# A change to a kernel

A Trainium2 kernel in raw Bass. Each change is traced through the code before it is run; then its result is given, and at the end why.

## The inputs

From the reference program:

~~~python
D_MODEL = 1024
BATCH = 1
SEQ = 256
DEPTH = 1
D_MIX = D_MODEL
ATT_HEADS = 8
ATT_KV_HEADS = 2
ATT_HEAD_DIM = D_MIX // 16
ATT_WIDTH = ATT_HEADS * ATT_HEAD_DIM
ATT_KV_WIDTH = ATT_KV_HEADS * ATT_HEAD_DIM
WINDOW = 128
MLSTM_HEADS = 4
MLSTM_WIDTH = D_MIX - ATT_WIDTH
MLSTM_HEAD_DIM = MLSTM_WIDTH // MLSTM_HEADS
MLSTM_CHUNK = 64
QK_CONV_WIDTH = 4
IN_COLS = ATT_WIDTH + 2 * ATT_KV_WIDTH + 4 * MLSTM_WIDTH + 2 * MLSTM_HEADS
X_HEADS = 4
X_HEAD_DIM = D_MODEL // X_HEADS
MEM_LEN = 256
D_FF = 2816
FFN_CONV_WIDTH = 3
RMS_EPS = 1e-6
NEG_BIG = -1e30
DEPTH_2 = 2
N_MIXERS = 4
LN_EPS = 1e-5
NEG_INF = -1e30
BIG = 1e9
D_FF_2 = -(-8 * D_MODEL // (3 * 256)) * 256
CONV_WIDTH = 31
NSA_HEAD_DIM = 64
NSA_HEADS = D_MODEL // NSA_HEAD_DIM
NSA_KV_GROUPS = 4
NSA_CMP_BLOCK = 32
NSA_CMP_STRIDE = 16
NSA_SLC_BLOCK = 64
NSA_TOP_N = 16
NSA_LOCAL_BLOCKS = 2
NSA_WINDOW = 512
NSA_Q_CHUNK = 32
ROPE_THETA = 500000.0
ROPE_DIMS = NSA_HEAD_DIM // 4
S5_GROUP = 16
S5_STATE = 64
def setup_inputs(seed=0):
    out = dict(first_inputs(seed))
    for name, value in second_inputs(seed + 1).items():
        if name != "x":
            out[name + "_2"] = value
    return out
def setup_inputs(seed=0):
    import zlib
    import numpy as np
    out = dict(_drawn_inputs(seed))
    spreads = {}
    factors = {'norm_mix_g': 5.297,
     'conv_qk_b': 8.0,
     'attn_sinks': 2.783,
     'norm_xattn_g': 8.0,
     'norm_mem_g': 8.0,
     'norm_ffn_g': 3.213,
     'conv_ffn_b': 4.577,
     'norm_mix_2': 3.796,
     'norm_ffn_2': 3.145,
     'conv_b_in_2': 3.833,
     'conv_ln_g_2': 3.6,
     'conv_ln_b_2': 4.326,
     'nsa_q_gain_2': 8.0,
     'nsa_k_gain_2': 8.0,
     'nsa_cmp_pos_2': 35.148,
     'nsa_cmp_b1_2': 27.48}
    for name, (base, spread) in spreads.items():
        noise = np.random.default_rng([zlib.crc32(name.encode()), seed]).standard_normal(out[name].shape)
        drawn = base * np.exp(spread * noise) if base else spread * noise
        out[name] = jnp.asarray(drawn.astype(out[name].dtype))
    for name, factor in factors.items():
        out[name] = (out[name] * factor).astype(out[name].dtype)
    return out
~~~

## The kernel

This version passes the check below. Parts that the changes do not touch are left out, as marked.

~~~python
from contextlib import ExitStack
import numpy as np
import concourse.bass as bass
from concourse import mybir
F32 = mybir.dt.float32
F32R = mybir.dt.float32r
BF16 = mybir.dt.bfloat16
I32 = mybir.dt.int32
ACT = mybir.ActivationFunctionType
ALU = mybir.AluOpType
AX = mybir.AxisListType
P = 128
D = 1024
T = 256
KT = D // P
NT = T // P
HALF = 64
ATT_HEADS, ATT_KV, ATT_DIM = 8, 2, 64
ATT_W = ATT_HEADS * ATT_DIM
WINDOW = 128
ML_HEADS, ML_DIM = 4, 128
ML_W = ML_HEADS * ML_DIM
QK_TAPS = 4
X_HEADS, X_DIM = 4, 256
FF = 2816
# ... lines 26 to 37 stand in the diff
N_CMP = (T - CMP_BLOCK) // CMP_STRIDE + 1
CMP_W = 16
SLC_BLOCK, TOP_N, NSA_WINDOW = 64, 16, 512
ROPE_THETA, ROPE_HALF = 500000.0, 8
RMS_EPS, LN_EPS = 1e-6, 1e-5
MASKED = -1e30
assert T // SLC_BLOCK <= TOP_N and T <= NSA_WINDOW
PAIR = 2 * P
UNIT = KT * PAIR
GATE_COLS = 32 + ML_HEADS
FT_PART = FT // 2
# ... lines 49 to 53 left out
VECS = [
# ... lines 55 to 57 left out
    ("conv_w_dw", (CONV_TAPS - CONV_PE) * KT), ("conv_b_dw", KT), ("ln_g", KT), ("ln_b", KT),
# ... lines 59 to 66 left out
C32 = [("ident", P), ("ones", P), ("half_cols", 2), ("rotate", P), ("pick", ML_HEADS * P),
       ("cmp_seen", NT * CMP_W), ("inv_freq", 1), ("head_rows", NSA_R), ("ones_d", P)]
# ... lines 69 to 78 left out
WEIGHTS = {
# ... lines 80 to 82 left out
    "conv_in": (KT, PAIR), "conv_out": (KT, PAIR), "nsa_in": (KT, PAIR), "nsa_gates": (KT, 3 * NSA_HEADS),
# ... lines 84 to 86 left out
ORDER = (
# ... lines 88 to 90 left out
    + [("conv_in", i) for i in range(8)] + [("conv_out", i) for i in range(4)]
# ... lines 92 to 96 left out
LINEAR = (
# ... lines 98 to 103 left out
    + [("conv_in", n, "dve") for n in range(8)] + [("conv_out", n, "dve") for n in range(4)]
# ... lines 105 to 112 left out
for _, _, _who in LINEAR:
# ... lines 114 to 149 left out
UNIT_AT, UNIT_RELEASED, UNIT_LOW = unit_tables()
SWA = [(t, g) for t in range(NT) for g in range(ATT_KV)]
# ... lines 152 to 198 left out
    def add(self, instruction):
        self.n += 1
        return instruction.then_inc(self.sem, 1)
def build(nc, dram, out_dram):
    ctx = ExitStack()
    with ctx:
        def sb(name, width, dt=F32, scope=ctx):
            return scope.enter_context(nc.sbuf_tensor(name, [P, width], dt))
        S = {n: ctx.enter_context(nc.semaphore(n)) for n in SIGNALS}
# ... lines 208 to 213 left out
        c32 = sb("c32", C32_N)
# ... lines 215 to 222 left out
        banks = [ctx.enter_context(nc.psum_tensor(f"bank{i}", [P, BANK], F32)) for i in range(8)]
# ... lines 224 to 227 left out
        def vec(name, i=0, n=1):
            return vecs[:, VEC_AT[name] + i:VEC_AT[name] + i + n]
        def const(name):
            table, at = (c32, C32_AT) if name in C32_AT else (c16, C16_AT)
            a, n = at[name]
            return table[:, a:a + n]
# ... lines 234 to 301 left out
        conv, conv_th, conv_spare = (sb(n, w, F32, conf_scope)[:, :] for n, w in
                                     (("conv", KT * T), ("conv_th", 2 * T), ("conv_spare", 2 * T)))
        convt = tiles(conv)
        sb("conv_align", 16, F32, conf_scope)
        conv_act = Operand("conv_act", KT, conf_scope)
# ... lines 307 to 344 left out
        def unit_split(n):
            name, _ = ORDER[n]
            return tuple(unit_view(r, n % SPLIT_SLOTS, name).rearrange("p (k c) -> p k c", k=WEIGHTS[name][0])
                         for r in (high_ring, low_ring))
        def unit_raw(n):
            name, _ = ORDER[n]
# ... lines 351 to 359 left out
        def two(p):
            return slice(2 * p, 2 * p + 2)
# ... lines 362 to 364 left out
        def sync_program(sp):
# ... lines 366 to 388 left out
            sp.dma_start(c32[:, :], dram["c32"]).then_inc(S["consts_in"], 16)
# ... lines 390 to 409 left out
        def tensor_program(pe):
            waited = set()
            def mm(out, lhs, rhs, start, stop):
                return pe.matmul(out, lhs, rhs, start=start, stop=stop, skip_group_check=True)
            def mm3(out, lhs, rhs, start, stop):
                mm(out, lhs[0], rhs[0], start, False)
                mm(out, lhs[0], rhs[1], False, False)
                return mm(out, lhs[1], rhs[0], False, stop)
            def weights(n):
                by_dve, by_pool = UNIT_LOW[n]
                pe.wait_ge(S["weights_lo"], by_dve)
                if shared_with_pool(n):
                    pe.wait_ge(S["weights_lo_pool"], by_pool)
                return unit_split(n)
            def lin_free(name, n):
                before = LINEAR_AT[name, n] - 2
                if before >= 0:
                    who, value = LINEAR_READ[before]
                    pe.wait_ge(S["lin_read_" + who], value)
                return lin_bank(name, n)
# ... lines 430 to 435 left out
            def pair(name, n, unit, acts, ready=None, before=None, runs=None, freed=None):
                bank = lin_free(name, n)
                hi, lo = weights(unit)
                before = before or {}
                if runs is None:
                    runs = [(0, 0, KT), (1, 0, KT)]
                    if n == 0:
                        runs = [(0, 0, KT - 2), (1, 0, KT - 2), (0, KT - 2, KT), (1, KT - 2, KT)]
                first = runs[0]
                for run in runs:
                    c, k0, k1 = run
                    for k in range(k0, k1):
                        if (c, k) in before:
                            before[c, k]()
                        if ready is not None:
                            ready(k)
                        last = c == 1 and k == KT - 1
                        m = mm3(bank[:, c * T:(c + 1) * T], (hi[:, k, c * P:(c + 1) * P], lo[:, k, c * P:(c + 1) * P]),
                                (acts.hi[:, k, :], acts.lo[:, k, :]), k == 0 and (c == 0 or first[2] == KT), k == KT - 1)
                        if last:
                            m.then_inc(S["lin_done"], 1)
                        elif freed is not None and c == 1:
                            m.then_inc(freed, 1)
# ... lines 459 to 465 left out
            def token_tile(name, t, unit, acts, cols, c0=0, before=None):
                bank = lin_free(name, t)
                hi, lo = weights(unit) if t == 0 else unit_split(unit)
# ... lines 469 to 474 left out
                m.then_inc(S["lin_done"], 1)
# ... lines 476 to 549 left out
            def mlstm_scores(hd):
# ... lines 551 to 562 left out
                mm(ex[:, T:wide], const("ident16"), const("causal_t"), False, True).then_inc(S["ml_exponent"], 1)
# ... lines 564 to 567 left out
                mm(qk[:, T:wide], kt_[:, P:T], qt_[:, P:T], True, True).then_inc(S["ml_qk"], 1)
                if hd > 0:
                    pe.wait_ge(S["ml_end_exp"], hd)
                mm(em[:, 0:T], pick, gm_end[G, :], True, True).then_inc(S["ml_end"], 1)
# ... lines 572 to 608 left out
            def cross_values(n):
# ... lines 610 to 616 left out
                for j in range(2):
                    for i in range(2):
                        for kt in range(NT):
                            at = kt * D + (2 * hp + j) * X_DIM + i * P
                            m = mm(bank[:, (2 * j + i) * P:(2 * j + i + 1) * P], vc[:, at:at + P],
                                   pt[:, (2 * kt + j) * P:(2 * kt + j + 1) * P], kt == 0, kt == 1)
                m.then_inc(S["x_valued"], 1)
            def ffn(f, i, s):
# ... lines 625 to 627 left out
                for c2 in range(KT // 2):
                    bank = lin_free(f"down{f}", c2)
                    for c in range(2):
                        for part in range(2):
                            hi, lo = weights(w.down_unit + 4 * c2 + 2 * c + part)
                            for j in range(FT_PART):
# ... lines 634 to 636 left out
                                m = mm3(bank[:, c * T:(c + 1) * T], (hi[:, j, :], lo[:, j, :]),
                                        (w.hidden.hi[:, k, :], w.hidden.lo[:, k, :]), k == 0, k == FT - 1)
                            m.then_inc(S["lin_done" if c == 1 and part == 1 else "half_done"], 1)
            def twice_sums():
                sq = tiles(squares)
                pe.wait_ge(S["twice_gain"], 1)
                for k in range(KT):
                    if k % 2 == 0:
                        pe.wait_ge(S["twice_squared"], k // 2 + 1)
                    for t in range(NT):
                        m = mm(banks[2][:, 2 * t:2 * t + 2], sq[:, k, t * P:(t + 1) * P], square_gains[:, k, :],
# ... lines 648 to 655 left out
            def convolve(k):
                bank = banks[5 + k % 3]
                pe.wait_ge(S["conv_phases"], k + 1)
                if k >= 3:
                    pe.wait_ge(S["conv_done"], k - 2)
                delays = CONV_DELAYS[k]
                for half in range(2):
                    b = 2 * k + half
                    toep, out = toep_ring[b % CONV_RING], bank[:, half * P:(half + 1) * P]
                    pe.wait_ge(S[f"toep{b % CONV_RING}_in"], 16 * (b // CONV_RING + 1))
                    for d in range(delays):
                        m = mm(out, toep[:, d * P:(d + 1) * P], phases[:, b, d:d + P], d == 0, d == delays - 1)
                    m.then_inc(S["conv_pe"], 1)
            def conv_mean(k):
                pe.wait_ge(S["conv_done"], k + 1)
                out = banks[4][:, 0:T] if k < CONV_MOST else banks[4][:, T:2 * T]
                m = mm(out, const("ones_d"), convt[:, k, :], k == 0, k in (CONV_MOST - 1, KT - 1))
                if k == CONV_MOST - 1:
                    m.then_inc(S["conv_most"], 1)
                if k == KT - 1:
                    m.then_inc(S["conv_mean"], 1)
            def conv_variance(k):
                m = mm(banks[2][:, 0:T], const("ones_d"), tiles(squares)[:, k, :], k == 0, k == KT - 1)
                if k == KT - 1:
                    m.then_inc(S["conv_squares_summed"], 1)
            def conformer():
                unit = UNIT_AT["conv_in", 0]
# ... lines 683 to 692 stand in the diff
                for p in range(CONV_MOST // 2):
                    pe.wait_ge(S["conv_squared"], p + 1)
                    conv_variance(2 * p)
                    conv_variance(2 * p + 1)
                conv_mean(6)
                pe.wait_ge(S["conv_squared"], CONV_MOST // 2 + 1)
                conv_variance(6)
# ... lines 700 to 711 stand in the diff
                if r > 0:
                    pe.wait_ge(S["rot_inverse"], r)
                for c in range(2):
                    for t in range(NT):
                        at = (2 * c + t) * 2
                        m = mm(banks[3][:, at:at + 2], sq[:, c * T + t * P:c * T + (t + 1) * P], const("half_cols"), True, True)
                m.then_inc(S["rot_summed"], 1)
            def rot_spread(r):
                ex, bank = spares[r % 4], banks[4 + r % 2]
                pe.wait_ge(S["rot_spread_in"], r + 1)
                if r >= 2:
                    pe.wait_ge(S["rot_normed"], r - 1)
                for i in range(4):
                    m = mm(bank[:, i * P:(i + 1) * P], ex[:, i * P:(i + 1) * P], const("ident"), True, True)
                m.then_inc(S["rot_spread"], 1)
            def rot_turn(r):
# ... lines 728 to 731 left out
                mm(bank[:, :], const("rotate"), raws[r % 4], True, True).then_inc(S["rot_turned"], 1)
            def compress_first(c):
# ... lines 734 to 746 left out
                for l in range(CMP_BLOCK):
                    m = mm(view, w[:, l, :], s3[:, :, l:l + span:CMP_STRIDE], l == 0, l == CMP_BLOCK - 1)
                m.then_inc(S["cmp_first"], 1)
            def compress_second(c):
                if c == 1:
                    pe.wait_ge(S["w2_in"], 16)
                    pe.wait_ge(S["cmp_hidden"], 1)
                    for pr in range(2):
                        m = mm(banks[2][:, T + pr * P:T + (pr + 1) * P], hid_wide[:, pr * P:(pr + 1) * P], w2[:, P:2 * P], True, True)
                else:
                    pe.wait_ge(S["cmp_hidden"], 2)
                    m = mm(banks[2][:, T:T + 2 * N_CMP].rearrange("p (g n) -> p g n", g=2), w2[:, 0:P], hid_v[:, :, 0:N_CMP], True, True)
                m.then_inc(S["cmp_second"], 1)
            def nsa_scores(n):
# ... lines 761 to 771 left out
                if br == 0:
                    view = bank[:, 0:P].rearrange("p (g j n) -> p g j n", g=2, j=NSA_R)
                    seen = const("cmp_mask")[:, t * CMP_W:(t + 1) * CMP_W].unsqueeze(1).broadcast_to([P, 2 * NSA_R, CMP_W])
                    mm(bank[:, 0:P].rearrange("p (h n) -> p h n", n=CMP_W), const("ident16"), seen, True, False)
                    for j in range(NSA_R):
                        m = mm(view[:, :, j, :], qt[:, pr * NSA_R + j, ts], kct_cmp[:, pr, :, :], False, j == NSA_R - 1)
                else:
                    keys, heads = (t + 1) * P, NSA_R // (t + 1)
                    view = bank[:, :].rearrange("p (h k) -> p h k", h=heads)
                    mm(view[:, :, keys - P:keys], const("ident16"), const("causal").unsqueeze(1).broadcast_to([P, heads, P]), True, False)
                    for i in range(heads):
                        m = mm(view[:, i, :], qt[:, pr * NSA_R + j0 + i, ts], kzt[:, br - 1, g, pr, 0:keys], False, i == heads - 1)
# ... lines 784 to 817 left out
            def nsa_project():
                unit, split = UNIT_AT["nsa_out", 0], [None, None]
                for k0 in (0, KT // 2):
                    for n in range(2):
# ... lines 822 to 824 left out
                        hi, lo = split[n]
# ... lines 826 to 832 left out
                        if k0 > 0:
                            m.then_inc(S["lin_done"], 1)
                for n in range(2, 4):
                    pair("nsa_out", n, unit + n, o)
            def nsa():
                unit = UNIT_AT["nsa_in", 0]
# ... lines 839 to 884 left out
            hi, lo = weights(0)
# ... lines 886 to 893 left out
            hi, lo = weights(1)
# ... lines 895 to 897 left out
            m.then_inc(S["lin_done"], 1)
# ... lines 899 to 925 left out
            unit = UNIT_AT["wkv_x", 0]
# ... lines 927 to 962 left out
        def vector_program(dve):
            step = Steps(S["dve_step"])
            def last_step():
                dve.wait_ge(step.sem, step.n)
            def low(n):
                hi, lo = unit_split(n)
                raw = unit_raw(n)
                for i, ks in enumerate(unit_halves(n)):
# ... lines 971 to 973 left out
                    dve.tensor_tensor(lo[:, ks, :], raw[:, ks, :], hi[:, ks, :], ALU.subtract).then_inc(S["weights_lo"], 1)
# ... lines 975 to 977 left out
            def arrived(name, n):
                dve.wait_ge(S["lin_done"], LINEAR_AT[name, n] + 1)
# ... lines 980 to 985 left out
            def h_low(i, src, gain, k):
                dve.wait_ge(S["h_hi"], KT * i + k + 1)
                dve.scalar_tensor_tensor(out=h.lo[:, k, :], in0=src[:, k, :], scalar=gain(k), in1=h.hi[:, k, :],
                                         op0=ALU.mult, op1=ALU.subtract).then_inc(S["h_lo"], 1)
# ... lines 990 to 1010 left out
            def gate_sums():
# ... lines 1012 to 1016 left out
                dve.tensor_scalar(gf, gf, vec("b_f")[G, :], None, ALU.add).then_inc(S["gate_log"], 1)
                step.add(dve.tensor_scalar(gi, gi, vec("b_i")[G, :], None, ALU.add))
                step.add(dve.memset(gneg, 1.0))
            def gate_scans():
# ... lines 1021 to 1025 left out
                dve.tensor_tensor(ga, gi, gb_, ALU.subtract).then_inc(S["gate_a"], 1)
# ... lines 1027 to 1032 left out
                dve.scalar_tensor_tensor(out=gm_end[G, :], in0=gb_, scalar=-1.0, in1=gmx, op0=ALU.mult,
                                         op1=ALU.subtract).then_inc(S["gate_scanned"], 1)
# ... lines 1035 to 1068 left out
            def swa_max(n):
# ... lines 1070 to 1082 left out
                dve.tensor_tensor(extra, sink, top, ALU.subtract).then_inc(S["swa_top"], 1)
            def swa_scale(n):
                t, _ = SWA[n]
# ... lines 1086 to 1100 left out
            def swa_low(n):
# ... lines 1102 to 1105 left out
                dve.tensor_tensor(cat.lo[rows, 0:4, ts], src, cat.hi[rows, 0:4, ts], ALU.subtract).then_inc(S["swa_lo"], 1)
# ... lines 1107 to 1111 left out
            def mlstm_out(hd):
# ... lines 1113 to 1125 left out
                dve.tensor_tensor(cat.lo[:, 4 + hd, :], den, cat.hi[:, 4 + hd, :], ALU.subtract).then_inc(S["ml_lo"], 1)
# ... lines 1127 to 1168 left out
            def cross_low(n):
# ... lines 1170 to 1173 left out
                dve.tensor_tensor(xo.lo[:, hs, ts], src, xo.hi[:, hs, ts], ALU.subtract).then_inc(S["x_lo"], 1)
# ... lines 1175 to 1206 left out
            def ffn_low(f, i):
                w = ffns[f]
                dve.wait_ge(S[f"up{f}_hi"], i + 1)
                dve.tensor_tensor(w.hidden.lo[:, two(i), :], pairs_of(w.y[i % 2]), w.hidden.hi[:, two(i), :],
                                  ALU.subtract).then_inc(S[f"up{f}_lo"], 1)
# ... lines 1212 to 1233 left out
            def twice_gains():
                g1 = vec("norm_final_g", 0, KT)
                step.add(dve.tensor_tensor(both_gains, g1, vec("norm_mix_2", 0, KT), ALU.mult))
# ... lines 1237 to 1263 left out
            def rescale_x():
                dve.wait_ge(S["twice_squared"], 4)
                for k in range(KT):
                    dve.scalar_tensor_tensor(out=xt[:, k, :], in0=xt[:, k, :], scalar=vec("norm_final_g", k),
                                             in1=banks[3][:, 0:T], op0=ALU.mult, op1=ALU.mult).then_inc(S["x_rescaled"], 1)
            def conv_taps(k):
                acc, first = convt[:, k, :], 2 * CONV_DELAYS[k] - 1
                dve.wait_ge(S["conv_u"], k + 2 - k % 2)
                for tap in range(first, CONV_TAPS):
                    w, src = vec("conv_w_dw", (tap - CONV_PE) * KT + k), u[:, k, tap:tap + T]
                    if tap == first:
                        step.add(dve.tensor_scalar(acc, src, w, vec("conv_b_dw", k), ALU.mult, ALU.add))
# ... lines 1276 to 1278 left out
            def conv_add(k):
                last_step()
                dve.wait_ge(S["conv_pe"], 2 * k + 2)
                for half in range(2):
                    rows = slice(half * HALF, (half + 1) * HALF)
                    for phase in range(2):
                        src = banks[5 + k % 3][phase * HALF:(phase + 1) * HALF, half * P:(half + 1) * P]
                        dst = convt[rows, k, phase:T:2]
                        m = dve.tensor_tensor(dst, src, dst, ALU.add)
                m.then_inc(S["conv_done"], 1)
            def conv_in(n):
                i = n // 2
                if n % 2 == 0:
                    if n > 0:
                        dve.wait_ge(S["conv_u"], n)
                    scaled(conv_th, "conv_in", n)
                    return
                scaled(conv_spare, "conv_in", n)
                kept(dve, "conv_in", n)
                for c in range(2):
                    k = 2 * i + c
                    dve.wait_ge(S["conv_gate"], k + 1)
                    dve.scalar_tensor_tensor(out=u[:, k, U_PAD:], in0=conv_spare[:, c * T:(c + 1) * T],
                                             scalar=vec("conv_b_in", k), in1=conv_th[:, c * T:(c + 1) * T],
                                             op0=ALU.add, op1=ALU.mult).then_inc(S["conv_u"], 1)
            def conv_norm():
                last = KT - 1
# ... lines 1306 to 1312 stand in the diff
                dve.wait_ge(S["conv_done"], KT)
# ... lines 1314 to 1346 stand in the diff
                step.add(dve.memset(phases[:, :, 0:U_PAD // 2], 0.0))
                for n in range(8):
                    if n == 0:
                        twice_scale()
                        twice_rows()
                    conv_in(n)
                    if n < 7:
                        low(unit + n + 3)
                    if n >= 2:
                        conv_taps(n - 2)
                        conv_add(n - 2)
                    if n == 0:
# ... lines 1359 to 1364 stand in the diff
                low(unit + 10)
                dve.wait_ge(S["x_rescaled"], KT)
                for n in range(4):
                    add_to_x("conv_out", n)
                    norm_low(5, xt, gain_of("norm_ffn_2"), n)
                    low(UNIT_AT["conv_out", 0] + n + 3)
            def norm_low(i, src, gain, p):
                for k in (2 * p, 2 * p + 1):
                    h_low(i, src, gain, k)
            def rot_scale(r):
                s_a, s_b, s_c = rot_cols[r]
# ... lines 1376 to 1381 left out
                dve.tensor_copy(ex.rearrange("p (a d) -> p a d", a=8),
                                s_c.unsqueeze(2).broadcast_to([P, 8, HALF])).then_inc(S["rot_spread_in"], 1)
# ... lines 1384 to 1389 left out
            def rot_add(r):
# ... lines 1391 to 1394 left out
                dve.tensor_tensor(pairs_of(rot), pairs_of(banks[6 + r % 2][:, :]),
                                  rope_sin[:, :].unsqueeze(1).broadcast_to(shape), ALU.mult).then_inc(S["rot_sin"], 1)
                dve.wait_ge(S["rot_normed"], r + 1)
                step.add(dve.tensor_tensor(pairs_of(raw), pairs_of(raw), rope_cos[:, :].unsqueeze(1).broadcast_to(shape), ALU.mult))
# ... lines 1399 to 1408 left out
            def compress_first(c):
                z, z2, z3 = cmp_z[c]
                dve.wait_ge(S["cmp_first"], 2 - c)
                step.add(dve.tensor_tensor(b1[:, c:c + 1], banks[2][:, 2 * N_CMP:2 * N_CMP + 1], vec("cmp_b1", c), ALU.add))
# ... lines 1413 to 1428 left out
                for g in range(2):
                    half, shape = slice(g * HALF, (g + 1) * HALF), [HALF, 2, NSA_R, N_CMP]
                    a, b = (v[half, :].rearrange("p (r n) -> p r n", r=2).unsqueeze(2).broadcast_to(shape) for v in (z, z3))
# ... lines 1432 to 1446 left out
            def nsa_max(n):
# ... lines 1448 to 1451 left out
                if br == 0:
# ... lines 1453 to 1457 left out
                    dve.tensor_tensor(n_p[n % 3][:, 0:P].rearrange("p (h n) -> p h n", n=CMP_W), view,
                                      top.unsqueeze(2).broadcast_to([P, 2 * NSA_R, CMP_W]), ALU.subtract).then_inc(S["n_top"], 1)
# ... lines 1460 to 1464 left out
            def nsa_scale(n):
# ... lines 1466 to 1486 left out
                dve.tensor_tensor(p, p, inv.unsqueeze(2).broadcast_to([P, heads, width]), ALU.mult).then_inc(S["n_scaled"], 1)
            def nsa_low(n):
# ... lines 1489 to 1493 left out
                dve.tensor_tensor(o.lo[:, hs, ts], banks[6 + b % 2][:, :].rearrange("p (h q) -> p h q", h=NSA_R),
                                  o.hi[:, hs, ts], ALU.subtract).then_inc(S["n_lo"], 1)
            def nsa():
                unit = UNIT_AT["nsa_in", 0]
# ... lines 1498 to 1657 left out
        def gpsimd_program(pool):
            step = Steps(S["pool_step"])
            def low_second_half(n):
                hi, lo = unit_split(n)
                raw, ks = unit_raw(n), unit_halves(n)[1]
                pool.wait_ge(S["weights_hi"], 2 * n + 2)
                pool.tensor_tensor(lo[:, ks, :], raw[:, ks, :], hi[:, ks, :], ALU.subtract).then_inc(S["weights_lo_pool"], 1)
# ... lines 1665 to 1671 left out
            def conv_centred():
                centre = conv_th[:, 0:T]
                pool.wait_ge(S["conv_centre"], 1)
                for p in range(CONV_MOST // 2):
                    pool.tensor_tensor(tiles(squares)[:, two(p), :], convt[:, two(p), :],
                                       centre.unsqueeze(1).broadcast_to([P, 2, T]), ALU.subtract).then_inc(S["conv_centred"], 1)
                pool.wait_ge(S["conv_done"], KT - 1)
                pool.tensor_tensor(tiles(squares)[:, KT - 2, :], convt[:, KT - 2, :], centre, ALU.subtract).then_inc(S["conv_centred"], 1)
            def compress_positions():
                pool.wait_ge(S["norm_summed"], 6)
                pool.memset(hid_wide, 0.0).then_inc(S["cmp_clear"], 1)
                for c in range(2):
                    pool.memset(csrc[c][:, 2 * T:3 * T], 0.0).then_inc(S["cmp_zero"], 1)
                    pool.wait_ge(S["cmp_zero"], c + 1)
                    pool.tensor_copy(csrc[c][:, 2 * T:2 * T + CMP_BLOCK],
                                     vec("cmp_pos", c * CMP_BLOCK, CMP_BLOCK)).then_inc(S["cmp_pos"], 1)
# ... lines 1688 to 1707 left out
        def scalar_program(act):
            step = Steps(S["act_step"])
            def last_step():
                act.wait_ge(step.sem, step.n)
            def high(n):
                hi, _ = unit_split(n)
# ... lines 1714 to 1718 left out
                for ks in unit_halves(n):
                    act.activation(hi[:, ks, :], raw[:, ks, :], ACT.Copy).then_inc(S["weights_hi"], 1)
# ... lines 1721 to 1723 left out
            def arrived(name, n):
                act.wait_ge(S["lin_done"], LINEAR_AT[name, n] + 1)
                return lin_bank(name, n)
            def tokens(dst, name, t, cols):
                bank = arrived(name, t)
                act.activation(dst, bank[:, 0:cols], ACT.Copy, scale=token_scale[:, t:t + 1]).then_inc(S["lin_read_act"], 1)
            def load_sqrt():
                act.activation(warm, warm, ACT.Sqrt)
            def norm_pair(src, gain, p):
                for k in (2 * p, 2 * p + 1):
                    act.activation(h.hi[:, k, :], src[:, k, :], ACT.Copy, scale=gain(k)).then_inc(S["h_hi"], 1)
                sq = tiles(squares)[:, two(p), :]
                act.activation(sq, src[:, two(p), :], ACT.Square).then_inc(S["norm_squared"], 1)
# ... lines 1737 to 1741 left out
            def gate_softplus():
# ... lines 1743 to 1747 left out
                act.activation(gz, gz, ACT.Ln, bias=1.0).then_inc(S["gate_softplus"], 1)
            def tanh_qk(n):
                act.wait_ge(S["mqk_conv"], 2 * n + 2)
                act.activation(pairs_of(conv_tanh[n % 2]), mqkt[:, 2 * n:2 * n + 2, :], ACT.Tanh, scale=0.5).then_inc(S["mqk_tanh"], 1)
            def tanh_mo(n):
                dst = mo[:, 2 * n * T:2 * (n + 1) * T]
                kept(act, "mo", n)
                act.activation(dst, dst, ACT.Tanh, scale=0.5).then_inc(S["mo_tanh"], 1)
# ... lines 1756 to 1758 left out
            def swa_exp(n):
# ... lines 1760 to 1767 left out
                for b, at in enumerate(SWA_SCORES[n]):
                    for i in range(per):
                        j = b * per + i
                        act.activation(p[:, j, :], banks[at][:, i * keys:(i + 1) * keys], ACT.Exp, bias=neg[:, j:j + 1],
                                       scale=ATT_DIM ** -0.5, accum_out=den[:, j:j + 1])
                act.wait_ge(S["swa_top"], 2 * n + 2)
                act.activation(extra, extra, ACT.Exp).then_inc(S["swa_exp"], 1)
            def swa_turned(n):
                act.wait_ge(S["swa_turned"], SWA_BANKS[n] - len(SWA_TRANSPOSES[n]) + 1)
                act.wait_ge(S["swa_valued"], n)
                act.activation(swa_pt[:, 0:BANK], banks[SWA_TRANSPOSES[n][0]][:, :], ACT.Copy).then_inc(S["swa_pt_act"], 1)
            def swa_high(n):
# ... lines 1780 to 1782 left out
                act.activation(cat.hi[rows, 0:4, ts], banks[SWA_VALUES[n]][rows, :].rearrange("p (h q) -> p h q", h=4),
                               ACT.Copy).then_inc(S["swa_hi"], 1)
            def mlstm_exp(hd):
# ... lines 1786 to 1791 left out
                act.activation(expw[b][:, 0:T], banks[3][:, 0:T], ACT.Exp, bias=a_cols[:, hd:hd + 1]).then_inc(S["ml_exp"], 1)
                act.activation(expw[b][:, T:wide], banks[3][:, T:wide], ACT.Exp,
                               bias=a_cols[:, ML_HEADS + hd:ML_HEADS + hd + 1]).then_inc(S["ml_exp"], 1)
                act.wait_ge(S["ml_end"], hd + 1)
                act.activation(inv_m[b], banks[5][:, 0:T], ACT.Exp).then_inc(S["ml_end_exp"], 1)
            def mlstm_out(hd):
# ... lines 1798 to 1801 left out
                act.activation(cat.hi[:, 4 + hd, :], den, ACT.Copy).then_inc(S["ml_hi"], 1)
# ... lines 1803 to 1805 left out
            def cross_exp(n):
# ... lines 1807 to 1811 left out
                for j in range(2):
                    m = act.activation(p[:, j, :], banks[CROSS_SCORES[n]][:, j * T:(j + 1) * T], ACT.Exp, bias=neg[:, j:j + 1],
                                       scale=X_DIM ** -0.5, accum_out=den[:, j:j + 1])
                m.then_inc(S["x_exp"], 1)
            def cross_turned(n):
# ... lines 1817 to 1819 left out
                act.activation(x_pt[n % 2][:, :], banks[CROSS_TRANSPOSES[n]][:, :], ACT.Copy).then_inc(S["x_pt"], 1)
            def cross_high(n):
# ... lines 1822 to 1824 left out
                act.activation(xo.hi[:, hs, ts], banks[CROSS_VALUES[n]][:, :].rearrange("p (h q) -> p h q", h=4),
                               ACT.Copy).then_inc(S["x_hi"], 1)
# ... lines 1827 to 1829 left out
            def ffn(f, s, after_add):
                w = ffns[f]
                norm_root(s)
                for n in range(FT):
                    i, b = n // 2, n // 2 % 2
                    high(w.up_unit + n + 3)
                    if n % 2 == 0:
# ... lines 1837 to 1842 left out
                        act.activation(w.y[b], w.t[b], ACT.Silu).then_inc(S[f"up{f}_silu"], 1)
                    else:
                        kept(act, f"up{f}", n)
                        act.activation(w.hidden.hi[:, two(i), :], pairs_of(w.y[b]), ACT.Copy).then_inc(S[f"up{f}_hi"], 1)
# ... lines 1847 to 1859 left out
            def twice_pair(p):
# ... lines 1861 to 1863 left out
                for k in (2 * p, 2 * p + 1):
                    act.activation(h.hi[:, k, :], xt[:, k, :], ACT.Copy, scale=both_gains[:, k:k + 1]).then_inc(S["h_hi"], 1)
                act.activation(tiles(squares)[:, two(p), :], xt[:, two(p), :], ACT.Square).then_inc(S["twice_squared"], 1)
                if p == KT // 2 - 1:
                    load_sqrt()
            def conv_phases(k):
                for half in range(2):
                    rows = slice(half * HALF, (half + 1) * HALF)
                    act.wait_ge(S["conv_u"], k + 1)
                    for phase in range(2):
                        m = act.activation(phases[phase * HALF:(phase + 1) * HALF, 2 * k + half, U_PAD // 2:],
                                           u[rows, k, U_PAD + phase:U_PAD + T:2], ACT.Copy)
                m.then_inc(S["conv_phases"], 1)
            def conformer():
                unit = UNIT_AT["conv_in", 0]
                high(unit + 2)
# ... lines 1880 to 1883 left out
                for n in range(8):
                    high(unit + n + 3)
                    if n % 2 == 0:
                        kept(act, "conv_in", n)
                        for c in range(2):
                            g = conv_th[:, c * T:(c + 1) * T]
                            act.activation(g, g, ACT.Sigmoid, bias=vec("conv_b_in", KT + n + c)).then_inc(S["conv_gate"], 1)
# ... lines 1891 to 1894 left out
                act.wait_ge(S["conv_most"], 1)
                kept(act, "conv_in", 7)
                act.activation(conv_th[:, 0:T], banks[4][:, 0:T], ACT.Copy, scale=KT / CONV_MOST).then_inc(S["conv_centre"], 1)
                for p in range(CONV_MOST // 2):
                    act.wait_ge(S["conv_centred"], p + 1)
                    sq = tiles(squares)[:, two(p), :]
                    act.activation(sq, sq, ACT.Square).then_inc(S["conv_squared"], 1)
                for k in (KT - 2, KT - 1):
                    if k == KT - 2:
                        act.wait_ge(S["conv_centred"], CONV_MOST // 2 + 1)
                    else:
                        act.wait_ge(S["conv_last_centred"], 1)
                    sq = tiles(squares)[:, k, :]
# ... lines 1908 to 1920 stand in the diff
                        high(UNIT_AT["conv_out", 0] + n + 3)
                    norm(n)
                high(UNIT_AT["conv_out", 0] + 6)
            def load_w1(c):
                act.dma_start(w1, dram["cmp_w1"][c]).then_inc(S["w1_in"], 16)
            def rot_square(r):
                kept(act, "nsa_in", rot_pair[r])
                if r >= 4:
                    act.wait_ge(S["rot_done"], r - 3)
                act.activation(spares[r % 4], raws[r % 4], ACT.Square).then_inc(S["rot_squared"], 1)
            def rot_root(r):
                _, s_b, s_c = rot_cols[r]
                act.wait_ge(S["rot_inverse"], r + 1)
                act.activation(s_c, s_b, ACT.Sqrt).then_inc(S["rot_root"], 1)
            def compress_tanh(c):
                _, z2, z3 = cmp_z[c]
                act.wait_ge(S["cmp_tanh_in"], 2 - c)
                act.activation(z3, z2, ACT.Tanh, scale=float(np.sqrt(2 / np.pi))).then_inc(S["cmp_tanh"], 1)
            def vsw_tile(v, t):
# ... lines 1940 to 1943 left out
                for g in range(2):
                    m = act.activation(dst[:, :, g * (P + HALF):g * (P + HALF) + HALF],
                                       bank[:, 0:PAIR].rearrange("p (r c) -> p r c", r=2)[:, :, g * HALF:(g + 1) * HALF],
                                       ACT.Copy, scale=token_scale[:, t:t + 1])
                m.then_inc(S["lin_read_act"], 1)
            def nsa_gates(t):
# ... lines 1950 to 1952 left out
                act.activation(g, g, ACT.Tanh, scale=0.5).then_inc(S["gate_tanh"], 1)
            def nsa_exp(n):
# ... lines 1955 to 1958 left out
                if br == 0:
                    act.activation(p[:, 0:P], p[:, 0:P], ACT.Exp, scale=NSA_DIM ** -0.5).then_inc(S["n_exp"], 1)
# ... lines 1961 to 1964 left out
                for i in range(heads):
                    m = act.activation(p[:, i * keys:(i + 1) * keys], bank[:, i * keys:(i + 1) * keys], ACT.Exp, bias=neg[:, i:i + 1],
                                       scale=NSA_DIM ** -0.5, accum_out=den[:, i:i + 1])
                m.then_inc(S["n_exp"], 1)
            def nsa_turned(n):
# ... lines 1970 to 1973 left out
                act.activation(n_pt[n % 2][:, 0:width], banks[4 + n % 2][:, 0:width], ACT.Copy).then_inc(S["n_pt"], 1)
            def nsa_high(n):
# ... lines 1976 to 1980 left out
                act.activation(o.hi[:, hs, ts], banks[6 + b % 2][:, :].rearrange("p (h q) -> p h q", h=NSA_R),
                               ACT.Copy).then_inc(S["n_hi"], 1)
            def nsa():
                unit = UNIT_AT["nsa_in", 0]
# ... lines 1985 to 1987 left out
                high(unit + 2)
                norm_root(5)
                for n in range(8):
                    high(unit + n + 3)
# ... lines 1992 to 2074 left out
            for p in range(KT // 2):
                act.activation(tiles(squares)[:, two(p), :], mem_t[:, two(p), :], ACT.Square).then_inc(S["norm_squared"], 1)
            high(13)
            def h_free(k):
                if k < KT - 1:
                    act.wait_ge(S["h_free"], k + 1)
                else:
                    act.wait_ge(S["lin_done"], LINEAR_AT["mo", 1] + 1)
            for k in range(KT):
                h_free(k)
                act.activation(h.hi[:, k, :], mem_t[:, k, :], ACT.Copy, scale=vec("norm_mem_g", k)).then_inc(S["h_hi"], 1)
# ... lines 2086 to 2130 left out
        with nc.Block() as block:
            @block.sync
            def _(eng):
                sync_program(eng)
            @block.tensor
            def _(eng):
                tensor_program(eng)
            @block.vector
            def _(eng):
                vector_program(eng)
            @block.scalar
            def _(eng):
                scalar_program(eng)
            @block.gpsimd
            def _(eng):
                gpsimd_program(eng)
def constants():
# ... lines 2148 to 2171 left out
    c32 = np.concatenate([f[n].astype(np.float32) for n, _ in C32], 1)
# ... lines 2173 to 2182 left out
def lay_out(a):
# ... lines 2184 to 2260 left out
    c32, c16 = constants()
# ... lines 2262 to 2290 left out
~~~

## The check

Each version is built for the chip and then run in the instruction-level simulator with its race detector on. The run must end, and the outputs must be finite and agree with the reference within bounds. A version can fail by a data race, a semaphore race, a deadlock, NaN or inf, wrong values, a read of memory that it has not written, or a refusal by the build. The simulator fills memory that was never written with NaN and refuses most reads of bytes that still belong to an earlier tile.

## Change 1, to the kernel above

~~~diff
--- before.py
+++ after.py
@@ -26,12 +26,13 @@
 FT = FF // P
 FFN_TAPS = 3
 CONV_TAPS = 31
-CONV_DELAYS = [10] * 5 + [12] * 3
+CONV_DELAYS = [10] * 5 + [12, 12, 14]
 CONV_WIDTH = max(CONV_DELAYS) * P
 CONV_PE = 2 * min(CONV_DELAYS) - 1
 CONV_BLOCKS = D // HALF
 CONV_RING = 4
 CONV_MOST = 6
+CONV_WARM = 8
 NSA_HEADS, NSA_GROUPS, NSA_DIM = 16, 4, 64
 NSA_R = NSA_HEADS // NSA_GROUPS
 CMP_BLOCK, CMP_STRIDE = 32, 16
@@ -683,10 +684,10 @@
                 for n in range(8):
                     before = {0: {(1, KT - 4): twice_sums}, 1: {(0, 4): twice_first, (1, 0): twice_rows}}
                     pair("conv_in", n, unit + n, h, h_ready(4) if n == 0 else None, before.get(n))
+                    if n >= 2:
+                        convolve(n - 2)
                     if n >= 3:
                         conv_mean(n - 3)
-                    if n >= 2:
-                        convolve(n - 2)
                 convolve(6)
                 conv_mean(5)
                 convolve(7)
@@ -700,12 +701,21 @@
                 conv_mean(7)
                 pe.wait_ge(S["conv_squared"], CONV_MOST // 2 + 2)
                 conv_variance(7)
-                def conv_ready(k):
-                    if k % 2 == 0:
-                        pe.wait_ge(S["conv_lo"], k // 2 + 1)
+                for _ in range(CONV_WARM):
+                    mm(banks[3][:, 0:T], const("ones_d"), c32[:, 0:T], True, True)
                 unit = UNIT_AT["conv_out", 0]
-                for n in range(4):
-                    pair("conv_out", n, unit + n, conv_act, conv_ready if n == 0 else None)
+                outs = [lin_free("conv_out", n) for n in range(2)]
+                pairs = [weights(unit + n) for n in range(2)]
+                for k in range(KT):
+                    pe.wait_ge(S["conv_lo"], k + 1)
+                    for bank, (hi, lo) in zip(outs, pairs):
+                        for c in range(2):
+                            m = mm3(bank[:, c * T:(c + 1) * T], (hi[:, k, c * P:(c + 1) * P], lo[:, k, c * P:(c + 1) * P]),
+                                    (conv_act.hi[:, k, :], conv_act.lo[:, k, :]), k == 0 and c == 0, k == KT - 1)
+                        if k == KT - 1:
+                            m.then_inc(S["lin_done"], 1)
+                for n in range(2, 4):
+                    pair("conv_out", n, unit + n, conv_act)
             def rot_sums(r):
                 sq = spares[r % 4]
                 pe.wait_ge(S["rot_squared"], r + 1)
@@ -1306,7 +1316,7 @@
                 centre, off_sq = conv_th[:, 0:T], conv_spare[:, 0:T]
                 off, mean = conv_th[:, T:2 * T], conv_spare[:, T:2 * T]
                 var, root, inverse = off_sq, squares[:, 0:T], squares[:, T:2 * T]
-                most, rest = banks[4][:, 0:T], banks[4][:, T:2 * T]
+                rest = banks[4][:, T:2 * T]
                 def subtract(p):
                     dve.tensor_tensor(convt[:, two(p), :], convt[:, two(p), :],
                                       mean.unsqueeze(1).broadcast_to([P, 2, T]), ALU.subtract).then_inc(S["conv_less_mean"], 1)
@@ -1314,33 +1324,31 @@
                 dve.wait_ge(S["conv_centre"], 1)
                 dve.tensor_tensor(tiles(squares)[:, last, :], convt[:, last, :], centre, ALU.subtract).then_inc(S["conv_last_centred"], 1)
                 dve.wait_ge(S["conv_mean"], 1)
-                step.add(dve.tensor_scalar(off, most, 1.0 - KT / CONV_MOST, None, ALU.mult))
-                last_step()
                 step.add(dve.tensor_tensor(off, off, rest, ALU.add))
                 last_step()
-                step.add(dve.tensor_tensor(mean, off, centre, ALU.add))
                 step.add(dve.tensor_tensor(off_sq, off, off, ALU.mult))
                 last_step()
-                dve.wait_ge(S["conv_centred"], CONV_MOST // 2 + 1)
-                subtract(0)
-                subtract(1)
                 dve.wait_ge(S["conv_squares_summed"], 1)
                 dve.scalar_tensor_tensor(out=var, in0=banks[2][:, 0:T], scalar=LN_EPS, in1=off_sq, op0=ALU.add,
                                          op1=ALU.subtract).then_inc(S["conv_var"], 1)
-                subtract(2)
-                subtract(3)
+                step.add(dve.tensor_tensor(mean, off, centre, ALU.add))
+                last_step()
+                dve.wait_ge(S["conv_centred"], CONV_MOST // 2 + 1)
+                subtract(0)
                 dve.wait_ge(S["conv_root"], 1)
                 step.add(dve.reciprocal(inverse, root))
                 last_step()
-                dve.wait_ge(S["conv_less_mean"], KT // 2)
-                root_pair = inverse.unsqueeze(1).broadcast_to([P, 2, T])
-                for p in range(KT // 2 + 1):
-                    if p < KT // 2:
-                        dve.tensor_tensor(convt[:, two(p), :], convt[:, two(p), :], root_pair, ALU.mult).then_inc(S["conv_scaled"], 1)
-                    if p >= 1:
-                        dve.wait_ge(S["conv_hi"], p)
-                        dve.tensor_tensor(conv_act.lo[:, two(p - 1), :], convt[:, two(p - 1), :],
-                                          conv_act.hi[:, two(p - 1), :], ALU.subtract).then_inc(S["conv_lo"], 1)
+                for k in range(KT + 2):
+                    if k < KT:
+                        if k % 2 == 0:
+                            dve.wait_ge(S["conv_less_mean"], k // 2 + 1)
+                        dve.tensor_tensor(convt[:, k, :], convt[:, k, :], inverse, ALU.mult).then_inc(S["conv_scaled"], 1)
+                        if k % 2 == 0 and k + 2 < KT:
+                            subtract(k // 2 + 1)
+                    if k >= 2:
+                        dve.wait_ge(S["conv_hi"], k - 1)
+                        dve.tensor_tensor(conv_act.lo[:, k - 2, :], convt[:, k - 2, :],
+                                          conv_act.hi[:, k - 2, :], ALU.subtract).then_inc(S["conv_lo"], 1)
             def conformer():
                 unit = UNIT_AT["conv_in", 0]
                 step.add(dve.memset(u[:, :, 0:U_PAD], 0.0))
@@ -1359,6 +1367,8 @@
                         rescale_x()
                 conv_taps(6)
                 conv_add(6)
+                dve.wait_ge(S["conv_most"], 1)
+                step.add(dve.tensor_scalar(conv_th[:, T:2 * T], banks[4][:, 0:T], 1.0 - KT / CONV_MOST, None, ALU.mult))
                 conv_taps(7)
                 conv_add(7)
                 conv_norm()
@@ -1908,13 +1918,12 @@
                     act.activation(sq, sq, ACT.Square).then_inc(S["conv_squared"], 1)
                 act.wait_ge(S["conv_var"], 1)
                 act.activation(squares[:, 0:T], conv_spare[:, 0:T], ACT.Sqrt).then_inc(S["conv_root"], 1)
-                for p in range(KT // 2):
-                    act.wait_ge(S["conv_scaled"], p + 1)
-                    for k in (2 * p, 2 * p + 1):
-                        act.activation(convt[:, k, :], convt[:, k, :], ACT.Silu, scale=vec("ln_g", k),
-                                       bias=vec("ln_b", k)).then_inc(S["conv_silu"], 1)
-                    act.wait_ge(S["conv_silu"], 2 * p + 2)
-                    act.activation(conv_act.hi[:, two(p), :], convt[:, two(p), :], ACT.Copy).then_inc(S["conv_hi"], 1)
+                for k in range(KT):
+                    act.wait_ge(S["conv_scaled"], k + 1)
+                    act.activation(convt[:, k, :], convt[:, k, :], ACT.Silu, scale=vec("ln_g", k),
+                                   bias=vec("ln_b", k)).then_inc(S["conv_silu"], 1)
+                    act.wait_ge(S["conv_silu"], k + 1)
+                    act.activation(conv_act.hi[:, k, :], convt[:, k, :], ACT.Copy).then_inc(S["conv_hi"], 1)
                 norm = norm_after("conv_out", xt, gain_of("norm_ffn_2"))
                 for n in range(4):
                     if n < 3:
~~~

### Trace

1. The hunks, in order.
   - Constants: `CONV_DELAYS` becomes five 10s, 12, 12, 14, so `CONV_WIDTH` goes from 1536 to 1792. `CONV_WARM = 8` is new.
   - PE loop: `convolve(n - 2)` now precedes `conv_mean(n - 3)`. It touches banks 4 to 7, `conv_done` and `conv_pe`.
   - PE tail: eight warm matmuls write bank 3. `conv_out` 0 and 1 are interleaved over k on `conv_lo`, using two linear banks.
   - DVE `conv_norm`: the `most` read is removed, and the steps and the scaling are reordered per k (`conv_less_mean`, `conv_scaled`, `conv_hi`, `conv_lo`).
   - DVE conformer: a new read of `banks[4][:, 0:T]` into `conv_th[:, T:2 * T]` after `conv_most`.
   - ACT: silu and high parts go per k.

2. Delays. For k=7, `first = 2 * 14 - 1` = 27, so the DVE does taps 27 to 30 and the PE does 14 delays. The last phase read is columns 13 to 140, against an initial pad of `U_PAD // 2` plus 128 samples. `U_PAD` itself is left out; 12 delays read up to 138. Vector weights index (27-19)*KT+7 = 71, inside (31-19)*8 = 96. The tap at `first` still adds the bias. Each Toeplitz slot grows by 256 columns, 1 KiB if fp32, 4 KiB over four slots. Ring allocation, its DMA and the total are left out, so no refusal can be shown.

3. PE reorder. At n=3, `convolve(1)` runs and then `conv_mean(0)` waits `conv_done` 1. `conv_add(0)` needs `conv_pe` 2, given by `convolve(0)` at n=2. At n=5, `convolve(3)` waits `conv_done` 1. At n=7, `convolve(5)` waits 3 and `conv_mean(4)` waits 5, which needs `convolve(4)` from n=6. Then `convolve(6)` waits 4, `conv_mean(5)` waits 6, and `convolve(7)` waits 5. No cycle arises.

4. Does the new DVE wait on `conv_most` hang? It stands after `conv_add(6)`. `conv_most` needs `conv_mean(5)`, which needs `conv_done` 6, already given, and `convolve(6)`, which waits only on earlier signals. It completes.

5. The bytes of the new step. `conv_th[:, T:2 * T]` was last read by the DVE in `conv_in(7)`, after `conv_gate` 8. ACT later writes only columns 0 to T. The value reaches `off + rest` after `conv_add(7)`, whose `last_step()` covers the added step. The data path is sound: `conv_most` marks the completed sum in columns 0 to T.

6. Is the bank quiet during that read? The Trainium skill's PSUM page forbids two engines in one bank and quadrant at once, disjoint columns and read against read included.
   - PE side: `conv_mean(6)` writes `banks[4][:, T:2 * T]`. Before it, the PE waits `conv_squared` up to 3, and `conv_done` 7 inside `conv_mean`.
   - `conv_squared` 3 comes from ACT squaring after `conv_centred` 3, from Pool after `conv_centre`, from ACT after `conv_most`. None of these needs the new DVE read.
   - `conv_done` 7 is incremented by `conv_add(6)`, which precedes the new read.
   - Nothing else on the PE before `conv_mean(6)` waits on the new step. `convolve(7)` waits `conv_phases` 8 and `conv_done` 5.

   So the DVE read of bank 4 and the PE write of bank 4 have no order between them. Before the change, `most` was read after `conv_mean` 1, when both PE writes had ended.

7. The ACT side of the same bank. `act.wait_ge(S["conv_most"], 1)` is followed, after `kept`, by the copy of `banks[4][:, 0:T]` into `conv_th`. The DVE read waits the same `conv_most`. Neither waits for the other, so two readers can meet in bank 4, which the same page counts as a collision. Previously the DVE first waited `conv_centre`. Whether the detector flags read against read is not visible, but step 6 has a write.

8. Bank 4's accumulate bits. `conv_mean(6)` passes start False; bits for columns T to 2T were cleared by k=0's start and are still clear, so it overwrites. Values are right if no collision occurs.

9. Warm matmuls. `c32[:, 0:T]` is `ident` and `ones`, 256 loaded columns. `banks[3][:, 0:T]` was last seen read in `rescale_x`, at DVE iteration 0. The PE has since waited on `conv_done` from `conv_add`, later in the DVE's strict FIFO. One 256-column fp32 output fits a bank. No one reads it.

10. Interleaved `conv_out`. Both `lin_free` calls wait for the readers of `conv_in` 6 and 7. Units +8 and +9 are lowered at n=5 and n=6, before `conv_norm`; +10 comes later and is not needed here. For each bank, start is True only at k=0, c=0; c=1 finds cleared bits and overwrites. `lin_done` rises for n=0 and then n=1. This closes.

11. `conv_norm`. `off` then `off_sq` are separated by `last_step()`. The variance waits `conv_squares_summed`, and mean has its own `last_step()`. `subtract(0)` waits `conv_centred` 4, so Pool has finished reading `convt`. At k=0 the wait is less_mean 1, then scale, then `subtract(1)`. At k=4 it is 3, then `subtract(3)`. At k=6 it is 4. The low part of j=k-2 waits `conv_hi` k-1 = j+1. The last trip, k=9, waits 8.

12. ACT per k: silu k waits `conv_scaled` k+1, and the high copy waits `conv_silu` k+1. The PE waits `conv_lo` k+1, which implies high k. Counts end at 8 everywhere. Root and inverse overwrite squares 0 and 1 only after the sums are complete. This closes.

13. Weighing. The unordered pair on bank 4, the new DVE `tensor_scalar` against PE `conv_mean(6)`, is the fault shown by printed lines, with the ACT read beside it. The bytes are disjoint, so a purely byte-wise detector would let it pass; a detector that keeps PSUM by bank would not. Unseen space is a lesser risk. The forecast is a race reported on PSUM bank 4.

Verdict before the run: it fails with a data race (chance of passing: 42 in 100).

### Result

The version failed with a data race.

~~~text
PsumBankConflict: PSUM bank conflict (core 0): DVE READ(bank4) and the earlier Activation READ(bank4) both use PSUM bank 4, partitions 0-31, and nothing orders them: the earlier instruction is Activation instruction #386 and engine DVE is only synchronized with Activation instructions through #380.
Prior Instruction I-12837 : ACT Activation wait:S[lin_read_dve]>=59 out=[dt.float32@conv_th_set:[[512, 128], [1, 256]]] in=[dt.float32@bank4_set:[[512, 128], [1, 256]], 0, 1.3333333333333333, 0] func=ActivationFunctionType.Copy  update:S[conv_centre]++1
Current Instruction I-10903 : DVE TensorScalarPtr wait:S[conv_most]>=1 out=[dt.float32@conv_th_set+256:[[512, 128], [1, 256]]] in=[dt.float32@bank4_set:[[512, 128], [1, 256]], -0.33333333333333326] op0=AluOpType.mult reverse0=False op1=AluOpType.bypass reverse1=False apply_transpose=False is_tensor_scalar_addr=False is_scalar_tensor_tensor=False is_tensor_tensor_scan=False negate_second_output=False  update:S[dve_step]++1
~~~

## Trying a fix

Step 7 found the reported read pair: DVE's `tensor_scalar` waits only `conv_most` 1, as does Activation #386, the copy raising `conv_centre`, while DVE knows Activation through #380. Step 6's write by `conv_mean(6)` must follow too; reading before `conv_add(6)` lets `conv_done` 7 order it.

~~~diff
--- before.py
+++ after.py
@@ -1367,7 +1367,7 @@
                         rescale_x()
                 conv_taps(6)
+                dve.wait_ge(S["conv_centre"], 1)
+                step.add(dve.tensor_scalar(conv_th[:, T:2 * T], banks[4][:, 0:T], 1.0 - KT / CONV_MOST, None, ALU.mult))
                 conv_add(6)
-                dve.wait_ge(S["conv_most"], 1)
-                step.add(dve.tensor_scalar(conv_th[:, T:2 * T], banks[4][:, 0:T], 1.0 - KT / CONV_MOST, None, ALU.mult))
                 conv_taps(7)
                 conv_add(7)
~~~

`conv_centre` puts the DVE read after the ACT copy. `conv_add(6)` opens with `last_step()`, so `conv_done` 7 follows the read and holds back `conv_mean(6)`. The new wait should not deadlock: `conv_most` needs only `conv_done` 6, and ACT's `kept` needs `conv_in(7)`, already issued. Left-out ACT lines before the copy are likely harmless. The remaining risk is a second fault in the interleaved `conv_out`, the reordered `conv_norm` or bank 3, hidden until now; passing is likelier than not. Chance of passing: 83 in 100.

The patched version passed the check.

The pass confirms the new order and that the wait does not deadlock. The left-out ACT lines that the forecast guessed at stay unread, though the run ended, so they did not block the wait. The patched version was not run on a chip. "`conv_most` needs only `conv_done` 6" is false: `convolve(6)` comes earlier on the PE and waits `conv_phases` 7. Activation #386 does not wait only `conv_most` 1 either: `kept` follows, the message's wait for `lin_read_dve` 59, which left the pair unordered. The patch cures the fault; `conv_add(6)` can no longer overlap the ACT copy. By the printed waits, a read after `conv_mean` 1, as before the change, would be ordered too.

## Why change 1 failed

The deciding rule is per-bank ordering between engines, and the Trainium skill's PSUM page agrees. Its trn2 measurements have a ScalarE read with a VectorE read on one bank and quadrant raising `PSUM_COLLISION`, with mostly wrong data. So a chip could raise that error and return wrong data when the two reads overlap in time; this kernel was not run on one. Before the change, two waits protected the read of `most`: `conv_centre` 1 and `conv_mean` 1.

The trace in hindsight. The forecast was right, and step 7 decided it. Step 6 put another pair first, the DVE read against the PE write of `conv_mean(6)`. That pair is also unordered by the printed waits, but the message does not name it; the patched version orders both.

Step 12's "Counts end at 8 everywhere" holds for the per-k signals `conv_scaled`, `conv_silu`, `conv_hi` and `conv_lo`, but not everywhere: `conv_less_mean` ends at 4, as step 11 implies, and `conv_squared` at 5.

The result settles step 7's doubt, whether the detector flags two reads. On step 13's, the message speaks of the bank, but the two reads take the same columns, so disjoint columns were not put to the test. The space doubt of step 2 rested on left-out lines; the patched version keeps the same widths, so space did not refuse it.

To carry over. When a PSUM read is moved to an earlier wait, list every access of another engine to the same bank and quadrant, reads and other columns included, whatever signal releases it, and check that a wait, direct or through a chain, orders each against the moved read.
